# A change to a kernel

A Trainium2 kernel in Tile. Each change is traced through the code before it is run; then its result is given, and at the end why.

## The inputs

From the reference program:

~~~python
D_MODEL = 1024
BATCH = 1
SEQ = 512
DEPTH = 2
GRID_W = 64
CTX_LEN = 256
N_MIXERS = 2
N_HEADS = 16
HEAD_DIM = D_MODEL // N_HEADS
NA_KH = 8
NA_KW = 16
NA_QCB = NA_KW
NA_KCB = 2 * NA_KW
WA_KV_HEADS = 4
WA_GROUPS = N_HEADS // WA_KV_HEADS
WA_WINDOW = 128
WA_BLOCK = 128
D_FF = 2816
FFN_RES = 0.5
ROPE_BASE = 10000.0
N_MOD = 9
ALPHA = (2 * DEPTH) ** 0.25
BETA = (8 * DEPTH) ** -0.25
LN_EPS = 1e-5
NEG_INF = -1e30
N_NA_LAYERS = (DEPTH + 1) // 2
N_WA_LAYERS = DEPTH // 2
kernel_name = "hybrid_natten_swa_macaron_deepnorm"
_drawn_inputs = setup_inputs
def setup_inputs(seed: int = 0) -> dict:
    key = jax.random.key(seed)
    ks = jax.random.split(key, 16)
    f32 = jnp.float32
    dq = N_HEADS * HEAD_DIM
    dkv = WA_KV_HEADS * HEAD_DIM
    def nrm(k, shape, s):
        return jax.random.normal(k, shape, f32) * s
    return {
        "x": nrm(ks[0], (BATCH, SEQ, D_MODEL), 1.0),
        "c": nrm(ks[1], (BATCH, D_MODEL), 1.0),
        "ctx": nrm(ks[2], (BATCH, CTX_LEN, D_MODEL), 1.0),
        "c_ctx": nrm(ks[3], (D_MODEL,), 1.0),
        "w_mod": nrm(ks[4], (DEPTH, D_MODEL, N_MOD * D_MODEL), 0.5 * D_MODEL ** -0.5),
        "b_mod": nrm(ks[5], (DEPTH, N_MOD * D_MODEL), 0.02),
        "ln_g": 1.0 + nrm(ks[6], (DEPTH, 3, D_MODEL), 0.02),
        "ln_b": nrm(ks[7], (DEPTH, 3, D_MODEL), 0.02),
        "ffn_w_in": nrm(ks[8], (DEPTH, 2, D_MODEL, 2 * D_FF), D_MODEL ** -0.5),
        "ffn_w_out": nrm(ks[9], (DEPTH, 2, D_FF, D_MODEL), BETA * D_FF ** -0.5),
        "na_w_qkv": nrm(ks[10], (N_NA_LAYERS, D_MODEL, 3 * dq), D_MODEL ** -0.5),
        "na_w_o": nrm(ks[11], (N_NA_LAYERS, dq, D_MODEL), BETA * dq ** -0.5),
        "na_rpb": nrm(ks[12], (N_NA_LAYERS, N_HEADS, 2 * NA_KH - 1, 2 * NA_KW - 1), 0.1),
        "wa_w_qkv": nrm(ks[13], (N_WA_LAYERS, D_MODEL, dq + 2 * dkv), D_MODEL ** -0.5),
        "wa_w_o": nrm(ks[14], (N_WA_LAYERS, dq, D_MODEL), BETA * dq ** -0.5),
        "wa_sinks": nrm(ks[15], (N_WA_LAYERS, N_HEADS), 0.5),
    }
def setup_inputs(seed=0):
    import zlib
    import numpy as np
    out = dict(_drawn_inputs(seed))
    spreads = {}
    factors = {'ctx': 165.672, 'b_mod': 8.0, 'na_rpb': 58.878, 'wa_sinks': 178.929, 'c_ctx': 3.771}
    for name, (base, spread) in spreads.items():
        noise = np.random.default_rng([zlib.crc32(name.encode()), seed]).standard_normal(out[name].shape)
        drawn = base * np.exp(spread * noise) if base else spread * noise
        out[name] = __import__('jax').numpy.asarray(drawn.astype(out[name].dtype))
    for name, factor in factors.items():
        out[name] = (out[name] * factor).astype(out[name].dtype)
    return out
~~~

## The kernel

This version passes the check below. Parts that the changes do not touch are left out, as marked.

~~~python
import math
from contextlib import ExitStack
import concourse.bass as bass
import concourse.tile as tile
from concourse import mybir
from concourse._compat import with_exitstack
F32 = mybir.dt.float32
F32R = mybir.dt.float32r
BF16 = mybir.dt.bfloat16
I32 = mybir.dt.int32
AF = mybir.ActivationFunctionType
ALU = mybir.AluOpType
AX = mybir.AxisListType
PSUM = bass.MemoryType.PSUM
DRAM = bass.MemoryType.DRAM
P = 128
D = 1024
DT = D // P
NL = 512
NC = 256
NT = NL + NC
FF = 2816
NF = FF // P
NCH = NF // 2
EPS = 1e-5
ALPHA = 4.0 ** 0.25
BIG = 1e30
NH = 16
SLABS = 12
# ... lines 30 to 33 left out
def hybrid_kernel(ctx: ExitStack, tc: tile.TileContext, h0, cc, crow, wmod, wmodt, bmod, lnp, wst,
                  rpbp, nmask, sinks, ropec, rmat, ident, wmask, out):
    nc = tc.nc
    cp = ctx.enter_context(tc.tile_pool(name="cp", bufs=1))
    rp = ctx.enter_context(tc.tile_pool(name="rp", bufs=1))
    wp = ctx.enter_context(tc.tile_pool(name="wp", bufs=1))
    tp = ctx.enter_context(tc.tile_pool(name="tp", bufs=1))
    pp = ctx.enter_context(tc.tile_pool(name="pp", bufs=1, space=PSUM))
    dp = ctx.enter_context(tc.tile_pool(name="dp", bufs=1, space=DRAM))
    banks = {"mm": 2, "s": 2, "c": 2, "t": 1, "o": 1}
    def bank(tag, nm):
        return pp.tile([P, 512], F32, tag=tag, name=nm, bufs=banks[tag])
    def t2(nm, tag="t2"):
        return tp.tile([P, 512], F32, tag=tag, name=nm, bufs={"t2": 6, "ln": 2, "sl": 2}[tag])
# ... lines 48 to 53 left out
    bmod_sb = cp.tile([P, 2, 72], F32, name="bmod_sb")
    nc.scalar.dma_start(bmod_sb[:], bmod[:])
    lnp_sb = cp.tile([P, 2, 6, DT], F32, name="lnp_sb")
# ... lines 57 to 59 left out
    onesd = cp.tile([P, P], F32, name="onesd")
# ... lines 61 to 63 left out
    mod = [cp.tile([P, 72, 2], F32, name=f"mod{i}") for i in range(2)]
# ... lines 65 to 68 left out
    zspare = rp.tile([P, NL], F32, name="zspare")
    uh = [rp.tile([P, NT], F32R, name=f"uh{d}") for d in range(DT)]
    ul = [rp.tile([P, NT], F32R, name=f"ul{d}") for d in range(DT)]
    def zt(d, c0, c1):
        return zl[d][:, c0:c1] if c1 <= NL else z[d][:, c0:c1]
# ... lines 74 to 77 left out
        raw = wp.tile([P, 512], F32, tag="wr", name=f"wr{nm}", bufs=RAWS)
# ... lines 79 to 82 left out
    def split_w(hi, lo, src, mem=None, eng=nc.gpsimd):
# ... lines 84 to 89 left out
    ph, phase_of = {}, [None, ExitStack()]
    def phase(x):
        if phase_of[0] != x:
# ... lines 93 to 95 left out
            ph[x] = phase_of[1].enter_context(tc.tile_pool(name=f"ph{x}", bufs=1, reuse_waits="tile"))
    def wunit(slabs=False, again=None, adding=False):
# ... lines 98 to 101 left out
        for q in range(4):
# ... lines 103 to 105 left out
            if slabs:
                hi, lo = [ph["S"].tile([P, 512], F32R, tag="slab", name=f"w{x}{nm}", bufs=SLABS) for x in "hl"]
            else:
                hi, lo = ring_pair(nm)
            split_w(hi, lo, raw, mem if adding else None)
            hs.append(hi)
            ls.append(lo)
        return hs, ls
    def kw(w, k, c0, c1):
# ... lines 115 to 124 stand in the diff
            mm3(ps, kw(w, kk, m0, m0 + P), [t[kk][:, c0:c1] for t in (uh, ul)], k == 0, k == DT - 1)
    def gemv(layer, ch, pieces, tag):
        nm = f"{layer}_{ch}"
        ps = bank(tag, f"gm{nm}")
# ... lines 129 to 144 left out
    def gemv_bg(layer, ch):
        pieces = []
        for q in range(8):
            t = t2(f"wm{layer}_{ch}_{q}").rearrange("p (a b) -> p a b", a=1)
            nc.sync.dma_start(t[:], wmod[ch, q // 4, :, q % 4:q % 4 + 1, :])
# ... lines 150 to 183 stand in the diff
        while bg and pace[1] >= 1:
            pace[1] -= 1
            if next(bg[0][1], "end") == "end":
                bg.pop(0)
    def mvec(layer, m):
        return mod[layer][:, m * 8:m * 8 + 8, :]
    def derive(layer, ln, mlayer, m, q=None):
        nm = f"{layer}_{ln}_{mlayer}_{m}_{q}"
        sl = slice(0, DT) if q is None else slice(q * 2, q * 2 + 2)
        n = sl.stop - sl.start
        sc = cp.tile([P, n, 2], F32, name=f"sc{nm}")
        nc.vector.tensor_scalar(out=sc[:], in0=mvec(mlayer, m + 1)[:, sl, :], scalar1=1.0, scalar2=None, op0=ALU.add)
        if ln is None:
            return sc, mvec(mlayer, m)[:, sl, :], None, None
        bi = cp.tile([P, n, 2], F32, name=f"bi{nm}")
        g = lnp_sb[:, 0, layer * 3 + ln, :]
        b = lnp_sb[:, 1, layer * 3 + ln, :]
        nc.vector.tensor_tensor(out=bi[:], in0=sc[:], in1=b[:, :, None].broadcast_to([P, DT, 2]), op=ALU.mult)
        nc.vector.tensor_tensor(out=bi[:], in0=bi[:], in1=mvec(mlayer, m), op=ALU.add)
        nc.vector.tensor_tensor(out=sc[:], in0=sc[:], in1=g[:, :, None].broadcast_to([P, DT, 2]), op=ALU.mult)
        ag = cp.tile([P, DT], F32, name=f"ag{nm}")
        ab = cp.tile([P, DT], F32, name=f"ab{nm}")
        nc.vector.tensor_scalar(out=ag[:], in0=g, scalar1=ALPHA, scalar2=None, op0=ALU.mult)
        nc.vector.tensor_scalar(out=ab[:], in0=b, scalar1=ALPHA, scalar2=None, op0=ALU.mult)
        return sc, bi, ag, ab
    def gate(layer, m, w):
        gt = cp.tile([P, DT, 2], F32, name=f"gt{layer}_{m}")
        nc.vector.tensor_scalar(out=gt[:], in0=mvec(layer, m), scalar1=w, scalar2=None, op0=ALU.mult)
        return gt
# ... lines 213 to 216 left out
    def mod_out(nm, d, c0, c1, st, prm, rm=False, dd=None):
# ... lines 218 to 220 left out
        zs = zt(d, c0, c1)
        s1, s2 = sc[:, dd, st:st + 1], bi[:, dd, st:st + 1]
# ... lines 223 to 225 left out
            uf = gp.tile([P, 256], F32, tag="gs", name=f"uf{nm}_{d}", bufs=6)
# ... lines 227 to 230 left out
        uo, uv, lo, zv = uh[d][:, c0:c1], uf[:, :n], ul[d][:, c0:c1], zs
# ... lines 232 to 238 left out
        return hi, nc.vector.tensor_tensor(out=lo, in0=uv, in1=uo.bitcast(F32), op=ALU.subtract)
    def keep(d, c0, c1, prm, rm=False):
        zs = zt(d, c0, c1)
        if rm:
            room = zspare[:] if d == 0 else z[d - 1][:, 0:NL]
            nc.gpsimd.tensor_scalar(out=rowm(room), in0=rows(zs), scalar1=prm[2][:, d:d + 1], scalar2=prm[3][:, d:d + 1],
                                    op0=ALU.mult, op1=ALU.add)
            zl[d] = room
        elif prm[2] is None:
            nc.gpsimd.tensor_scalar(out=zs, in0=zs, scalar1=ALPHA, scalar2=0.0, op0=ALU.mult, op1=ALU.add)
        else:
            nc.gpsimd.tensor_scalar(out=zs, in0=zs, scalar1=prm[2][:, d:d + 1], scalar2=prm[3][:, d:d + 1],
                                    op0=ALU.mult, op1=ALU.add)
    def behind(x, y):
# ... lines 253 to 261 stand in the diff
        nc.vector.tensor_scalar(out=y.bitcast(I32), in0=ve.bitcast(I32), scalar1=-0.5, scalar2=float(0x5F3759DF),
                                op0=ALU.mult, op1=ALU.add)
        for _ in range(3):
            nc.vector.tensor_tensor(out=t, in0=ve, in1=y, op=ALU.mult)
            nc.vector.scalar_tensor_tensor(out=t, in0=t, scalar=-0.5, in1=y, op0=ALU.mult, op1=ALU.mult)
            last_rstd[0] = nc.vector.scalar_tensor_tensor(out=y, in0=t, scalar=1.5, in1=y, op0=ALU.add, op1=ALU.mult)
# ... lines 268 to 274 stand in the diff
        a = src(0, accs[0])
        for d in range(1, split):
            add(nc.gpsimd, accs[0], a, src(d, None))
            a = accs[0]
        a = src(split, part)
        for d in range(split + 1, DT):
            if d == DT - 1:
                add(nc.vector, part, a, accs[0])
            add(nc.vector, accs[1] if d == DT - 1 else part, a, src(d, None))
            a = part
        return accs[1]
    def spread(nm, y, n, tag):
# ... lines 287 to 292 stand in the diff
        nj = n // P
        pm = bank(tags[0], f"pm{nm}")[:, :n]
        for d in range(DT):
            nc.tensor.matmul(pm, onesd[:], zt(d, c0, c1), start=d == 0, stop=d == DT - 1)
        pv = bank(tags[1], f"pv{nm}")
        nc.tensor.matmul(pv[:, :nj], idn[:], zero[:, :nj], start=True, stop=False)
        for d in range(DT):
            zs = center(d, c0, c1, pm)
            sq = t2(f"sq{nm}_{d}", "ln")[:, :n]
# ... lines 302 to 305 left out
        ve = tp.tile([P, 4], F32, tag="ve", name=f"ve{nm}", bufs=2)[:, :nj]
        nc.vector.tensor_scalar(out=ve, in0=pv[:, :nj], scalar1=EPS, scalar2=None, op0=ALU.add)
        pr, _ = spread(nm, rstd(nm, ve, nj), n, tags[2])
        def norm(d):
            return nc.vector.tensor_tensor(out=zt(d, c0, c1), in0=zt(d, c0, c1), in1=pr, op=ALU.mult)
        return norm
    prev_ln, kept = [None], []
# ... lines 313 to 341 stand in the diff
            if d >= 2:
                behind(x, done[d - 2][0])
# ... lines 344 to 353 stand in the diff
    def ffn(nm, groups, gt, mid, post, units=(), opened={}, head=None, apart=None):
        units = list(units)
        head = head or groups
        def unit(slabs=False):
            return units.pop(0) if units else wunit(slabs)
        def av(w, f, g, gh, gl, ps=None, k0=0):
            c0, c1, st = g
            n = c1 - c0
            if ps:
                pa, pv = ps
# ... lines 364 to 371 stand in the diff
            nc.scalar.copy(gh[:, c0:c1], pv[:, :n])
            nc.vector.tensor_tensor(out=gl[:, c0:c1], in0=pv[:, :n], in1=gh[:, c0:c1].bitcast(F32), op=ALU.subtract)
        turn = [0]
# ... lines 375 to 389 stand in the diff
            return t[:, 0:nb * 256].rearrange("p (a s b) -> p s a b", s=2, b=P)[:, h]
# ... lines 391 to 405 stand in the diff
            op(nc.vector, x1, x1, (ul[j], 1), ALU.add)
            op(nc.vector, x1, x1, (ul[j], 0), ALU.subtract)
# ... lines 408 to 432 stand in the diff
            for j in range(4):
                for x, t in enumerate((uh, ul)):
                    nc.sync.dma_start(half(t[j], 1).bitcast(F32), saved[x, j].rearrange("p (a b) -> p a b", b=P))
# ... lines 436 to 454 left out
        def seven(un, u, gh, gl):
# ... lines 456 to 463 left out
            def op(out, x, y, o=ALU.add):
                last[0] = nc.vector.tensor_tensor(out=out, in0=x, in1=y, op=o)
# ... lines 466 to 470 left out
            va, vb = [ph["T"].tile([P, 384], F32, tag=f"y{i}", name=f"y{i}{un}", bufs=2 - i)[:, 0:n2] for i in range(2)]
# ... lines 472 to 489 left out
            op(x, va, x, ALU.subtract)
            finish(x, sa, 0)
            tick()
# ... lines 493 to 501 stand in the diff
            if not r and 0 < ci < NCH - 2:
                phase("T")
                pace[0] = each * weight[ci] / (4 if ci < s0 else 14)
# ... lines 505 to 511 stand in the diff
                    w = wunit(again=u, adding=True)
                    if ci == NCH - 3:
# ... lines 514 to 516 left out
                for i in range(2):
                    seven(f"{nm}_{ci}_{i}", wpos[0] + i, *gs[i])
                    while i == 0 and late_downs:
                        late_downs.pop()()
                late_downs.append(lagging)
# ... lines 522 to 535 stand in the diff
            cn = f"r{ci[1]}" if r else f"{ci}"
            gs = [[gp.tile([P, NT], F32R, tag="gs", name=f"g{x}{nm}_{cn}_{i}", bufs=6) for x in "hl"] for i in range(2)]
# ... lines 538 to 549 stand in the diff
                dn(b)
                post(1)
# ... lines 552 to 554 left out
            elif ci == NCH - 1:
                avs((a, 0), (a, 1))
                dn(a)
                avs((b, 0), (b, 1))
# ... lines 559 to 569 stand in the diff
                dn(a)
                dn(b)
# ... lines 572 to 575 left out
    def wo_pairs(nm, w, os, groups, gt, tags, base=0):
        for c0, c1, st in groups:
            for d in range(DT):
                pd = bank(tags[d % len(tags)], f"po{nm}_{c0}_{d}")[:, :c1 - c0]
# ... lines 580 to 585 stand in the diff
        if evq[0] % 2:
            nc.scalar.copy(out, in_)
        else:
            nc.vector.tensor_copy(out, in_)
    def slab(nm):
        return ph["S"].tile([P, NT], F32R, tag="slab", name=nm, bufs=SLABS)
    LOW, HIGH = slice(0, 64), slice(64, 128)
    def stack_q(q0, q1, c0, c1, src, scale):
        for q, hi, lo in ((q0, LOW, HIGH), (q1, HIGH, LOW)):
# ... lines 595 to 606 left out
    def v_tiles(nm, w, js=range(NT // P), tags=("mm",)):
        res = []
        for j in js:
# ... lines 610 to 615 stand in the diff
        return res
    def vtile(nm):
        return ph["S"].tile([P, 256], F32, tag="v", name=nm, bufs=9)
    def transpose(nm, p, order, tags):
        trq[0] += 1
        pt = bank(tags[trq[0] % len(tags)], f"tp{nm}")
        for j, s in enumerate(order):
            nc.tensor.transpose(pt[:, j * P:(j + 1) * P], p[:, s * P:(s + 1) * P], idn[:])
        n = len(order) * P
        evac(p[:, :n], pt[:, :n])
        return p
# ... lines 627 to 633 stand in the diff
    def scale_p(p, r):
        nc.gpsimd.tensor_scalar(out=p, in0=p, scalar1=r, scalar2=0.0, op0=ALU.mult, op1=ALU.add)
    def small(tag, nm):
        return tp.tile([P, 2], F32, tag=tag, name=nm, bufs=4)
# ... lines 638 to 644 left out
    def bias_tables():
        for r in range(8):
            behind(nc.sync.dma_start(xd[:, r], rpbp[:, :, 7 - r:15 - r]), loaded[0])
# ... lines 648 to 654 stand in the diff
            qk = [[slab(f"n{x}{qd}_{pr}") for x in ("q0", "q1", "k0", "k1", "l0", "l1")] for pr in range(2)]
            def half(pr, c0, c1, again=None):
                if ws[pr] is None or again is not None:
                    ws[pr] = wunit(again=again)
                sl = qk[pr]
# ... lines 660 to 671 stand in the diff
                vt = v_tiles(f"n{qd}", wv, range(4), ("mm", "c"))
                half(0, NL, NT, i0)
                half(1, NL, NT, i0 + 1)
                vt += v_tiles(f"n{qd}", wv, range(4, 6), ("mm", "c"))
# ... lines 676 to 689 left out
        def lat(qd, pr, st, oh, ol, cbs=range(4)):
# ... lines 691 to 695 left out
                nb = gp.tile([P, 3, 256], F32, tag="gs", name=f"nb{hh}_{cbs[0]}", bufs=6)
# ... lines 697 to 705 left out
            for cb in cbs:
                pts = []
                qc = slice(cb * P, (cb + 1) * P)
                for h in range(2):
# ... lines 710 to 716 left out
                    nc.vector.tensor_tensor_reduce(out=ps[:, 0:256], in0=ps[:, 0:256], in1=nbs[h][:, (0, 1, 1, 2)[cb], :],
                                                   scale=1.0, scalar=BIG, op0=ALU.add, op1=ALU.min, accum_out=m[:, 1:2])
# ... lines 719 to 722 left out
                    scale_p(p[:], l[:, 0:1])
                    pts.append(transpose(nm, p, range(4), ("t", "c")))
# ... lines 725 to 730 stand in the diff
            qk, vt, mx = st
            sl = qk[pr]
# ... lines 733 to 755 left out
            return [[gp.tile([P, NT], F32R, tag="gs", name=f"o{x}{qd}_{pr}", bufs=6) for x in "hl"] for pr in range(2)]
        st = proj(0)
        for qd in range(3):
            os = o_tiles(qd)
# ... lines 760 to 762 left out
            st = proj(qd + 1)
            if qd < 2:
                wo_pairs(f"n{qd}", wunit(), os, g2, gt, ("c", "mm"))
# ... lines 766 to 775 stand in the diff
            cself(3, pr, st, *room[2][pr])
        lat3(0, 0)
# ... lines 778 to 781 left out
        wo3(0)
        lat3(1, 0)
# ... lines 784 to 796 stand in the diff
            nc.sync.dma_start(t[:], ropec[:, i, :])
            rc.append(t)
# ... lines 799 to 801 left out
        def rope(nm, ps, scale):
# ... lines 803 to 808 left out
            nc.gpsimd.tensor_tensor(out=qe[:], in0=qe[:], in1=rc[0][:], op=ALU.mult)
            nc.vector.tensor_tensor(out=sn[:], in0=qe[:], in1=sn[:], op=ALU.add)
# ... lines 811 to 822 stand in the diff
            qs = []
# ... lines 824 to 829 stand in the diff
            return qs
        qs = proj(0)
        for i in range(2):
            ps = bank("mm", f"wkc{i}")
# ... lines 834 to 840 stand in the diff
            po = bank("o", f"wo{s}_{bs[0]}")
            def sink(h):
                return nsink[:, hd + 4 * h:hd + 4 * h + 1]
            for b in bs:
# ... lines 845 to 849 left out
                split = nw + NC > 512
# ... lines 851 to 884 left out
                for h in range(2):
# ... lines 886 to 889 left out
                    else:
                        nc.vector.tensor_tensor(out=lh, in0=lh, in1=le[:, h:h + 1], op=ALU.add)
                    nc.vector.reciprocal(lh, lh)
# ... lines 893 to 902 stand in the diff
                    return t[:, (kp * 2 + h) * 64:(kp * 2 + h + 1) * 64]
# ... lines 904 to 909 stand in the diff
            return [[gp.tile([P, NT], F32R, tag="gs", name=f"wo{x}{u}_{i}", bufs=6) for x in "hl"] for i in range(2)]
        for u in range(3):
            os = o_tiles(u)
            for i in range(2):
                attn(u * 2 + i, qs[i], *[t[:, 0:NL] for t in os[i]])
            qs = proj(u + 1)
            wo_pairs(f"w{u}", wunit(), os, [(0, NL, 0)], gt, ("mm",))
        os = o_tiles(3)
# ... lines 918 to 927 stand in the diff
    first, opened = [], []
    def open_av():
# ... lines 930 to 933 left out
        for (c0, c1, _), ps in zip(g2, opened[f]):
# ... lines 935 to 938 left out
    with tc.tile_pool(name="pre", bufs=1) as fp:
# ... lines 940 to 962 left out
        step_av(3, 0)
        step_av(3, 1)
# ... lines 965 to 1012 stand in the diff
    return w.reshape(DT, P, 256).transpose(1, 0, 2).reshape(P, 2048)
def _r_unit(w):
# ... lines 1015 to 1034 left out
        for ci in range(NCH):
# ... lines 1036 to 1040 left out
    wq = na_w_qkv[0]
    for qd in range(4):
        for pr in range(2):
# ... lines 1044 to 1051 left out
    wq = wa_w_qkv[0]
# ... lines 1053 to 1069 left out
    for v, cb in enumerate((0, 1, 3)):
# ... lines 1071 to 1080 left out
    rm = np.zeros((P, P), f)
# ... lines 1082 to 1097 left out
def kernel(**inputs):
# ... lines 1099 to 1106 left out
    for name in _NAMES:
        a = _np.ascontiguousarray(lay[name])
        arrays[f"in_{name}_dram"] = a
        args.append(nc.dram_tensor(f"in_{name}_dram", a.shape, _mybir.dt.from_np(a.dtype), kind="ExternalInput").ap())
    args.append(nc.dram_tensor("out_0_dram", (P, DT, NL), F32, kind="ExternalOutput").ap())
# ... lines 1112 to 1115 left out
~~~

## The check

Each version is built for the chip and then run in the instruction-level simulator with its race detector on. The run must end, and the outputs must be finite and agree with the reference within bounds. A version can fail by a data race, a semaphore race, a deadlock, NaN or inf, wrong values, a read of memory that it has not written, or a refusal by the build. The simulator fills memory that was never written with NaN and refuses most reads of bytes that still belong to an earlier tile. Tile gives a tile its slot at its first write; tiles of one tag take their slots in the order in which the code first writes them, while other ready work may be reordered; a deadlock over slots is found when the kernel is built.

## Change 1, to the kernel above

~~~diff
--- before.py
+++ after.py
@@ -115,10 +115,14 @@
         return [t[k // 2][:, k % 2 * 256 + c0:k % 2 * 256 + c1] for t in w]
     def rw(w, i, c0, c1):
         return [t[c0 // 256][:, i * 256 + c0 % 256:i * 256 + c0 % 256 + c1 - c0] for t in w]
+    last_pe, agenda = [None], {}
+    def at(point):
+        for f in agenda.pop(point, ()):
+            f()
     def mm3(ps, a, b, first, last):
         nc.tensor.matmul(ps, a[0], b[0], start=first, stop=False)
         nc.tensor.matmul(ps, a[0], b[1], start=False, stop=False)
-        nc.tensor.matmul(ps, a[1], b[0], start=False, stop=last)
+        last_pe[0] = nc.tensor.matmul(ps, a[1], b[0], start=False, stop=last)
     def mmk(ps, w, m0, c0, c1, k0=0):
         for k in range(DT):
             kk = (k + k0) % DT
@@ -150,34 +154,41 @@
             pieces.append(t)
         gemv(layer, ch, pieces, "o")
     bg, last, last_exp, wtq = [], [None], [None], [0]
-    def gemv_dve(layer, t0, t1, streams=(0, 1)):
-        acc = tp.tile([P, 48, 2, 2], F32, tag="gacc", name=f"ga{layer}_{t0}", bufs=1)[:, 0:t1 - t0]
-        def products(t, half, cb):
+    def gemv_dve(layer, *ranges):
+        def products(t, half, cb, out):
             wtq[0] += 1
-            w = zspare if wtq[0] % 3 == 0 else ph["T"].tile([P, 512], F32, tag="wt", name=f"wt{layer}_{t}_{half}", bufs=2)
+            nm = f"wt{layer}_{t}_{half}"
+            if phase_of[0] != "T":
+                w = t2(nm)
+            else:
+                w = zspare if wtq[0] % 3 == 0 else ph["T"].tile([P, 512], F32, tag="wt", name=nm, bufs=2)
             nc.sync.dma_start(w[:], wmodt[layer, t, half])
-            for st in streams:
+            for st in sorted(out):
                 junk = t2(f"jk{layer}_{t}_{half}_{st}", "ln")
                 x = nc.vector.tensor_tensor_reduce(out=junk[:], in0=w[:], in1=cb[st], scale=1.0, scalar=0.0,
-                                                   op0=ALU.mult, op1=ALU.add, accum_out=acc[:, t - t0, half, st:st + 1])
+                                                   op0=ALU.mult, op1=ALU.add, accum_out=out[st])
                 behind(x, last[0])
                 yield
         def steps():
-            for half in range(2):
-                cb = {}
-                for st in streams:
-                    nm = f"cb{layer}_{t0}_{half}_{st}"
-                    t = t2(nm, "ln")
-                    nc.sync.dma_start(t[:], crow[st, half:half + 1, :].broadcast_to([P, 512]))
-                    cb[st] = bank("ot"[st], nm)[:]
-                    behind(nc.scalar.activation(cb[st], t[:], AF.Silu), last_exp[0])
-                for t in range(t0, t1):
-                    yield from products(t, half, cb)
-            n = len(streams)
-            nc.vector.tensor_tensor(out=acc[:, :, 0, 0:n], in0=acc[:, :, 0, 0:n], in1=acc[:, :, 1, 0:n], op=ALU.add)
-            nc.vector.tensor_tensor(out=mod[layer][:, t0:t1, 0:n], in0=acc[:, :, 0, 0:n],
-                                    in1=bmod_sb[:, layer, t0:t1, None].broadcast_to([P, t1 - t0, n]), op=ALU.add)
-        bg.append((2 * len(streams) * (t1 - t0), steps()))
+            cb, now = {}, None
+            for i, (t0, t1, streams) in enumerate(ranges):
+                acc = tp.tile([P, 48, 2, 2], F32, tag="gacc", name=f"ga{layer}_{t0}", bufs=1)[:, 0:t1 - t0]
+                for half in ((0, 1), (1, 0))[i % 2]:
+                    if half != now:
+                        now, cb = half, {}
+                        for st in streams:
+                            nm = f"cb{layer}_{t0}_{half}_{st}"
+                            t = t2(nm, "ln")
+                            nc.sync.dma_start(t[:], crow[st, half:half + 1, :].broadcast_to([P, 512]))
+                            cb[st] = bank("ot"[st], nm)[:]
+                            behind(nc.scalar.activation(cb[st], t[:], AF.Silu), last_exp[0])
+                    for t in range(t0, t1):
+                        yield from products(t, half, cb, {st: acc[:, t - t0, half, st:st + 1] for st in streams})
+                n = len(streams)
+                nc.vector.tensor_tensor(out=acc[:, :, 0, 0:n], in0=acc[:, :, 0, 0:n], in1=acc[:, :, 1, 0:n], op=ALU.add)
+                nc.vector.tensor_tensor(out=mod[layer][:, t0:t1, 0:n], in0=acc[:, :, 0, 0:n],
+                                        in1=bmod_sb[:, layer, t0:t1, None].broadcast_to([P, t1 - t0, n]), op=ALU.add)
+        bg.append((sum(2 * len(st) * (t1 - t0) for t0, t1, st in ranges), steps()))
     pace = [0.0, 0.0]
     def tick():
         pace[1] += pace[0]
@@ -253,9 +264,9 @@
         if y is not None and x.ins.engine == y.ins.engine:
             tc.add_manual_dep(x.ins, y.ins.name, mybir.DependencyInfo(
                 mybir.DependencyClass.NoSync, mybir.DependencyReason.DATA), reason="order")
-    last_rstd = [None]
+    last_rstd, hold = [None], [None]
     def add(eng, out, a, b):
-        behind(eng.tensor_tensor(out=out, in0=a, in1=b, op=ALU.add), last_rstd[0])
+        behind(eng.tensor_tensor(out=out, in0=a, in1=b, op=ALU.add), hold[0])
     def rstd(nm, ve, n, room=None):
         y, t = [tp.tile([P, 4], F32, tag=x, name=f"{x}{nm}", bufs=2)[:, :n] for x in "yt"]
         t = t if room is None else room
@@ -268,7 +279,7 @@
         return y
     def center(d, c0, c1, pm):
         zs = zt(d, c0, c1)
-        behind(nc.vector.tensor_tensor(out=zs, in0=zs, in1=pm, op=ALU.subtract), last_rstd[0])
+        behind(nc.vector.tensor_tensor(out=zs, in0=zs, in1=pm, op=ALU.subtract), hold[0])
         return zs
     def total(nm, n, src, split, part):
         accs = [t2(f"{nm}_{i}")[:, :n] for i in range(2)]
@@ -287,6 +298,7 @@
         pr = bank(tag, f"pr{nm}")
         for j in range(n // P):
             x = nc.tensor.matmul(pr[:, j * P:(j + 1) * P], y[:, j:j + 1].broadcast_to([P, P]), idn[:], start=True, stop=True)
+            behind(x, last_pe[0])
         return pr[:, :n], x
     def layer_norm_pe(nm, c0, c1, tags):
         n = c1 - c0
@@ -313,29 +325,35 @@
     def layer_norm(nm, c0, c1, tag):
         n = c1 - c0
         nj = n // P
-        bk = bank(tag, f"pm{nm}")
-        pm = bk[:, 0:n]
-        part = bk[:, 256:256 + n] if n <= 256 else bank("t", f"pp{nm}")[:]
-        acc = total(f"as{nm}", n, lambda d, acc: zt(d, c0, c1), 4, part)
-        nc.tensor.matmul(pm, onesd[:], acc, start=True, stop=True)
-        def square(d, acc):
-            zs = center(d, c0, c1, pm)
-            sq = acc if acc is not None else t2(f"sq{nm}_{d}", "ln")[:, :n]
-            nc.scalar.activation(sq, zs, AF.Square)
-            return sq
-        acc = total(f"aq{nm}", n, square, 3, part)
-        pv = bank(tag, f"pv{nm}")
-        for j in range(nj):
-            x = nc.tensor.matmul(pv[:, j:j + 1], acc[:, j * P:(j + 1) * P], onesd[:, 0:1], start=True, stop=True)
-            behind(x, prev_ln[0])
-        ve = pv[:, 8:8 + nj]
-        nc.vector.tensor_scalar(out=ve, in0=pv[:, :nj], scalar1=EPS, scalar2=None, op0=ALU.add)
-        pr, prev_ln[0] = spread(nm, rstd(nm, ve, nj, pv[:, 16:16 + nj]), n, tag)
+        v = {}
+        def sums():
+            v["bk"] = bk = bank(tag, f"pm{nm}")
+            v["part"] = bk[:, 256:256 + n] if n <= 256 else bank("t", f"pp{nm}")[:]
+            v["acc"] = total(f"as{nm}", n, lambda d, acc: zt(d, c0, c1), 4, v["part"])
+        def centers():
+            pm = v["bk"][:, 0:n]
+            behind(nc.tensor.matmul(pm, onesd[:], v["acc"], start=True, stop=True), last_pe[0])
+            def square(d, acc):
+                zs = center(d, c0, c1, pm)
+                sq = acc if acc is not None else t2(f"sq{nm}_{d}", "ln")[:, :n]
+                nc.scalar.activation(sq, zs, AF.Square)
+                return sq
+            v["acc"] = total(f"aq{nm}", n, square, 3, v["part"])
+        def variance():
+            pv = bank(tag, f"pv{nm}")
+            for j in range(nj):
+                x = nc.tensor.matmul(pv[:, j:j + 1], v["acc"][:, j * P:(j + 1) * P], onesd[:, 0:1], start=True, stop=True)
+                behind(x, prev_ln[0])
+                behind(x, last_pe[0])
+            ve = pv[:, 8:8 + nj]
+            nc.vector.tensor_scalar(out=ve, in0=pv[:, :nj], scalar1=EPS, scalar2=None, op0=ALU.add)
+            v["y"] = rstd(nm, ve, nj, pv[:, 16:16 + nj])
+        def spreading():
+            v["pr"], prev_ln[0] = spread(nm, v["y"], n, tag)
         def norm(d):
-            return nc.vector.tensor_tensor(out=zt(d, c0, c1), in0=zt(d, c0, c1), in1=pr, op=ALU.mult)
-        return norm
-    def ln_mod(nm, c0, c1, st, prm, rm, tag):
-        norm = layer_norm(nm, c0, c1, tag)
+            return nc.vector.tensor_tensor(out=zt(d, c0, c1), in0=zt(d, c0, c1), in1=v["pr"], op=ALU.mult)
+        return [sums, centers, variance, spreading], norm
+    def mods(nm, norm, c0, c1, st, prm, rm):
         done = []
         for d in range(DT):
             x = norm(d)
@@ -344,10 +362,6 @@
             if d >= 3:
                 behind(x, done[d - 3][1])
             done.append(mod_out(nm, d, c0, c1, st, prm, rm))
-        kept.append(lambda: [keep(d, c0, c1, prm, rm) for d in range(DT)])
-    def flush():
-        while kept:
-            kept.pop(0)()
     def accumulate(pd, d, c0, c1, st, gt):
         last[0] = nc.vector.scalar_tensor_tensor(out=zt(d, c0, c1), in0=pd, scalar=gt[:, d, st:st + 1], in1=zt(d, c0, c1),
                                        op0=ALU.mult, op1=ALU.add)
@@ -364,8 +378,10 @@
             else:
                 pa = bank("mm", f"pa{nm}_{f}_{c0}")
                 mmk(pa[:, :n], w, 0, c0, c1, k0)
+                at(f"pa{nm}_{f}_{c0}")
                 pv = bank("c", f"pv{nm}_{f}_{c0}")
                 mmk(pv[:, :n], w, P, c0, c1, k0)
+                at(f"pv{nm}_{f}_{c0}")
             sl = t2(f"sl{nm}_{f}_{c0}", "sl")
             nc.scalar.activation(sl[:, :n], pa[:, :n], AF.Silu)
             last[0] = nc.vector.tensor_tensor(out=pv[:, :n], in0=pv[:, :n], in1=sl[:, :n], op=ALU.mult)
@@ -375,15 +391,18 @@
         def next_bank(nm):
             turn[0] += 1
             return bank(("mm", "s", "c")[turn[0] % 3], nm)
-        def down(w, ci, gs, g, spread):
+        def down(w, ci, gs, g, spread, tags="sst"):
             c0, c1, st = g
             for d in range(DT):
                 pn = f"pd{nm}_{ci}_{c0}_{d}"
-                pd = (next_bank(pn) if spread else bank("sst"[d % 3], pn))[:, :c1 - c0]
+                pd = (next_bank(pn) if spread else bank(tags[d % 3], pn))[:, :c1 - c0]
                 for i in range(2):
                     mm3(pd, rw(w, i, d * P, (d + 1) * P), [t[:, c0:c1] for t in gs[i]], i == 0, i == 1)
                 accumulate(pd, d, c0, c1, st, gts[0])
-        gts = []
+                at(pn)
+                if thin[0]:
+                    tick()
+        gts, thin = [], [False]
         nb = groups[-1][1] // 256
         n2 = nb * P
         def half(t, h):
@@ -391,15 +410,18 @@
         def as_half(t):
             return t.rearrange("p (a b) -> p a b", b=P)
         ts = [[[None, None] for _ in range(4)] for _ in range(3)]
+        paced = nb == 3
         def op(eng, out, a, b, o):
             a, b = [half(y[0], y[1]).bitcast(F32) if isinstance(y, tuple) else as_half(y) for y in (a, b)]
-            behind(eng.tensor_tensor(out=as_half(out), in0=a, in1=b, op=o), last[0])
+            x = eng.tensor_tensor(out=as_half(out), in0=a, in1=b, op=o)
+            if paced:
+                behind(x, last[0])
         def save(saved):
             for j in range(4):
                 for x, t in enumerate((uh, ul)):
                     nc.sync.dma_start(saved[x, j].rearrange("p (a b) -> p a b", b=P), half(t[j], 1).bitcast(F32))
         def sums(j):
-            x1, x2 = [bank("s", f"x{nm}_{j}_{i}")[:, 0:n2] for i in range(2)]
+            x1, x2 = [bank("s", f"x{nm}_{j}_{i}")[:, 0:n2] if paced else t2(f"x{nm}_{j}_{i}")[:, 0:n2] for i in range(2)]
             x3 = t2(f"x{nm}_{j}_2")[:, 0:n2]
             k = j + 4
             op(nc.vector, x1, (uh[j], 1), (uh[j], 0), ALU.subtract)
@@ -408,25 +430,23 @@
             op(nc.gpsimd, x3, (uh[k], 1), (uh[j], 1), ALU.subtract)
             op(nc.gpsimd, x3, x3, (ul[k], 1), ALU.add)
             op(nc.gpsimd, x3, x3, (ul[j], 1), ALU.subtract)
-            def split(i, x):
+            op(nc.vector, x2, (uh[k], 1), x1, ALU.subtract)
+            op(nc.vector, x2, x2, (ul[k], 1), ALU.add)
+            for i, x in enumerate((x1, x2, x3)):
                 hi, lo = [ph["T"].tile([P, 384], F32R, tag=f"T{i}{j}{y}", name=f"T{nm}_{i}_{j}{y}", bufs=1)[:, 0:n2] for y in "hl"]
                 nc.scalar.copy(hi, x)
-                behind(nc.vector.tensor_tensor(out=lo, in0=x, in1=hi.bitcast(F32), op=ALU.subtract), last[0])
+                y = nc.vector.tensor_tensor(out=lo, in0=x, in1=hi.bitcast(F32), op=ALU.subtract)
+                if paced:
+                    behind(y, last[0])
                 ts[i][j] = [as_half(hi), as_half(lo)]
-            op(nc.vector, x2, (uh[k], 1), x1, ALU.subtract)
-            op(nc.vector, x2, x2, (ul[k], 1), ALU.add)
-            split(0, x1)
-            split(1, x2)
-            split(2, x3)
         def fourth():
             for j in range(4):
-                x = bank("s", f"x{nm}_{j}_3")[:, 0:n2]
+                x = t2(f"x{nm}_{j}_4")[:, 0:n2]
                 k = j + 4
-                ys = [t2(f"x{nm}_{j}_{i}")[:, 0:n2] for i in (4, 5)]
-                for i, t in enumerate((uh, ul)):
-                    nc.gpsimd.tensor_tensor(out=as_half(ys[i]), in0=ts[1][j][i].bitcast(F32), in1=half(t[k], 0).bitcast(F32),
-                                            op=ALU.subtract)
-                nc.vector.tensor_tensor(out=x, in0=ys[0], in1=ys[1], op=ALU.add)
+                for i, (a, b, o) in enumerate(((ts[1][j][0], half(uh[k], 0), ALU.subtract), (ts[1][j][1], half(ul[k], 0), ALU.subtract))):
+                    y = x if i == 0 else t2(f"x{nm}_{j}_5")[:, 0:n2]
+                    nc.gpsimd.tensor_tensor(out=as_half(y), in0=a.bitcast(F32), in1=b.bitcast(F32), op=o)
+                nc.vector.tensor_tensor(out=x, in0=x, in1=y, op=ALU.add)
                 nc.scalar.copy(half(uh[j], 1), as_half(x))
                 nc.vector.tensor_tensor(out=half(ul[j], 1), in0=as_half(x), in1=half(uh[j], 1).bitcast(F32), op=ALU.subtract)
         def restore(saved):
@@ -493,9 +513,9 @@
         if mid is not None:
             mid()
         gts.append(gt())
-        late_downs, js = [], [1, 2, 3]
+        late_downs, js = [], []
         s0 = 3 if opened else 2
-        weight = [0] + [1.3] * (s0 - 2) + [0.7 * (s0 - 2)] + [1.0] * (NCH - 2 - s0)
+        weight = [0] + [1.0] * (s0 - 2) + [0] + [1.0] * (NCH - 2 - s0) + [1.2] * (s0 - 1)
         each = sum(n + 1 for n, _ in bg) / (sum(weight) - 0.1)
         for ci in list(range(NCH)) + [("r", NCH - 2)]:
             r = isinstance(ci, tuple)
@@ -505,7 +525,9 @@
                 if ci == s0 - 1:
                     saved = dp.tile([2, 4, P, n2], F32, name=f"sv{nm}")
                     save(saved)
-                    sums(0)
+                    js = list(range(4))
+                    for _ in range(1 if paced else 4):
+                        sums(js.pop(0))
             if not r and s0 <= ci < NCH - 2:
                 gs = [[gp.tile([P, NT], F32R, tag="gs", name=f"g{x}{nm}_{ci}_{i}", bufs=6) for x in "hl"] for i in range(2)]
                 def lagging(ci=ci, gs=gs, u=wpos[0] + 2):
@@ -522,14 +544,13 @@
                 wpos[0] += 3
                 if ci == NCH - 3:
                     late_downs.pop()()
-                if ci == NCH - 3:
-                    pace[0] = 1
-                    while bg:
-                        tick()
                 continue
             if ci == NCH - 2:
                 phase("S")
             late = ci == NCH - 2
+            thin[0] = bool(bg) and NCH - 2 <= (0 if r else ci) < NCH - 3 + s0
+            if thin[0]:
+                pace[0] = each * 1.2 / 10
             if late:
                 again = wpos[0]
             w = [wunit(again=again + i) if r else unit(i == 2 and (ci == NCH - 1 or ci == 0 and apart is not None)) for i in range(3)]
@@ -538,12 +559,17 @@
             def avs(*todo):
                 for g, i in todo:
                     av(w[i], f"{cn}_{i}", g, *gs[i], opened.get((i, g)) if ci == 0 else None, 4 if late else 0)
-                    if not r and 0 < ci < s0:
+                    if thin[0] or not r and 0 < ci < s0:
                         tick()
                     if not r and ci == s0 - 1 and js:
                         sums(js.pop(0))
             def dn(g):
-                down(w[2], cn, gs, g, not r and 0 < ci < NCH - 2)
+                down(w[2], cn, gs, g, thin[0] or not r and 0 < ci < NCH - 2, "sss" if ci == 0 and apart else "sst")
+                if thin[0] and ci == NCH - 4 + s0:
+                    pace[0] = 1
+                    while bg:
+                        tick()
+                thin[0] = thin[0] and bool(bg)
             a, b = groups
             if r:
                 avs((b, 0), (b, 1))
@@ -559,11 +585,8 @@
                 post(0)
                 dn(b)
             elif ci == 0 and apart:
-                apart()
-                avs((head[0], 0), (head[0], 1))
-                dn(head[0])
-                avs(*[(g, i) for g in head[1:] for i in range(2)])
-                for g in head[1:]:
+                for g in head:
+                    avs((g, 0), (g, 1))
                     dn(g)
             else:
                 avs(*([(g, i) for g in head for i in range(2)] if ci == 0 else [(a, 0), (b, 0), (a, 1), (b, 1)]))
@@ -580,6 +603,7 @@
                 for i in range(2):
                     mm3(pd, rw(w, i, d * P, (d + 1) * P), [t[:, c0 - base:c1 - base] for t in os[i]], i == 0, i == 1)
                 accumulate(pd, d, c0, c1, st, gt)
+                at(f"po{nm}_{c0}_{d}")
     evq, trq = [0], [0]
     def evac(out, in_):
         evq[0] += 1
@@ -610,6 +634,7 @@
             ps = bank(tags[j % len(tags)], f"v{nm}_{j}")
             for k in range(DT):
                 mm3(ps[:, :256], [t[k][:, j * P:(j + 1) * P] for t in (uh, ul)], kw(w, k, 0, 256), k == 0, k == DT - 1)
+            at(f"v{nm}_{j}")
             vt = vtile(f"vt{nm}_{j}")
             evac(vt[:], ps[:, :256])
             res.append(vt)
@@ -627,7 +652,7 @@
     def pv_mm(po, terms):
         for i, t in enumerate(terms):
             for h in range(2):
-                nc.tensor.matmul(po[64 * h:64 * h + 64, :], t[h][0], t[h][1], start=i == 0, stop=i == len(terms) - 1)
+                last_pe[0] = nc.tensor.matmul(po[64 * h:64 * h + 64, :], t[h][0], t[h][1], start=i == 0, stop=i == len(terms) - 1)
     def split_o(oh, ol, po):
         nc.scalar.copy(oh, po)
         nc.vector.tensor_tensor(out=ol, in0=po, in1=oh.bitcast(F32), op=ALU.subtract)
@@ -648,7 +673,7 @@
         for h in range(NH):
             nc.sync.dma_start(yd[h], xd[h].rearrange("r c e -> r (c e)")[:, None, :].broadcast_to([8, 16, RW * 8]))
     KS = [0, 64, 192, 256]
-    def na_mixer(gt, ctx_ln, post):
+    def na_mixer(gt):
         def proj(qd):
             i0 = wpos[0]
             ws = [None, None]
@@ -660,12 +685,13 @@
                 tag = "c" if qd == 0 and pr else "mm"
                 ps = bank(tag, f"pq{qd}_{pr}_{c0}")[:, :c1 - c0]
                 mmk(ps, ws[pr], 0, c0, c1)
+                at(f"pq{qd}_{pr}_{c0}")
                 stack_q(*sl[0:2], c0, c1, ps, -0.125)
                 ps = bank(tag, f"pk{qd}_{pr}_{c0}")[:, :c1 - c0]
                 mmk(ps, ws[pr], P, c0, c1)
+                at(f"pk{qd}_{pr}_{c0}")
                 stack_k(*sl[2:6], c0, c1, ps)
             if qd == 0:
-                ctx_ln()
                 half(0, 0, NL)
                 half(1, 0, NL)
                 wv = wunit()
@@ -725,6 +751,7 @@
                 tl = (vt[0:2], mx[0:2], mx[1:3], vt[2:4])[cb] + vt[4:6]
                 pv_mm(po[:, qc], [[(vcols(t, pr, h), pts[h][:, j * P:(j + 1) * P]) for h in range(2)]
                                   for j, t in enumerate(tl)])
+                at(f"o{qd}_{pr}_{cb}")
             c = slice(cbs[0] * P, (cbs[-1] + 1) * P)
             split_o(oh, ol, po[:, c])
         def cself(qd, pr, st, oh, ol):
@@ -766,10 +793,11 @@
         w2, w3 = wunit(), wunit()
         pieces = [t[:, NL:NT] for t in uh + ul]
         room = [[pieces[i * 4 + pr * 2:i * 4 + pr * 2 + 2] for pr in range(2)] for i in range(3)]
+        room[1] = [[t[d][:, 256:512] for t in (uh, ul)] for d in range(2)]
         def wo2(i):
-            wo_pairs(f"n2_{i}", w2, os, g3[i:i + 1], gt, ("c", "mm"))
+            wo_pairs(f"n2_{i}", w2, os, g3[i:i + 1], gt, ("c", "mm") if i == 0 else ("c",))
         def wo3(i):
-            wo_pairs(f"n3_{i}", w3, room[i], g3[i:i + 1], gt, ("c", "mm"), g3[i][0])
+            wo_pairs(f"n3_{i}", w3, room[i], g3[i:i + 1], gt, ("c", "mm") if i == 0 else ("c", "s"), g3[i][0])
         def lat3(i, pr):
             lat(3, pr, st, *room[i][pr], range(2 * i, 2 * i + 2))
         def c3(pr):
@@ -784,13 +812,12 @@
         wo2(1)
         wo2(2)
         lat3(1, 1)
-        post(0)
         wo3(2)
         wo3(1)
     mkb = cp.tile([P, 2, P], BF16, name="mkb")
     idb = cp.tile([P, P], BF16, name="idb")
     nc.vector.tensor_copy(idb[:], idn[:])
-    def wa_mixer(gt, ctx_ln, post):
+    def wa_mixer(gt):
         rc = []
         for i in range(2):
             t = gp.tile([P, NL], F32, tag="gs", name=f"rc{i}", bufs=6)
@@ -811,12 +838,12 @@
             return sn
         iv = wpos[0]
         vt = v_tiles("w", wunit(), range(4), ("mm", "c"))
-        ctx_ln()
         w = wunit()
         ks = [[slab(f"wk{x}_{i}") for x in ("0", "1", "l0", "l1")] for i in range(2)]
         for i in range(2):
-            ps = bank("mm", f"wk{i}")
+            ps = bank("s", f"wk{i}")
             mmk(ps[:], w, i * P, 0, NL)
+            at(f"wk{i}")
             stack_k(*ks[i], 0, NL, rope(f"k{i}", ps, 1.0))
         def proj(u):
             w = wunit()
@@ -824,6 +851,7 @@
             for i in range(2):
                 ps = bank("mm", f"wq{u}_{i}")
                 mmk(ps[:], w, i * P, 0, NL)
+                at(f"wq{u}_{i}")
                 sl = [slab(f"wq{u}_{i}_{x}") for x in range(2)]
                 stack_q(*sl, 0, NL, rope(f"q{u}_{i}", ps, -0.125), 1.0)
                 qs.append(sl)
@@ -834,7 +862,7 @@
             mmk(ps[:, :NC], w, i * P, NL, NT)
             stack_k(*ks[i], NL, NT, ps[:, :NC])
         vt += v_tiles("w", wunit(again=iv), range(4, 6), ("mm", "c"))
-        def attn(s, q, oh, ol, bs=range(4)):
+        def attn(s, q, oh, ol, bs=range(4), tags=("t", "mm")):
             kp = s // 4
             k = ks[kp]
             hd = kp * 8 + s % 4
@@ -893,10 +921,10 @@
                     scale_p(es[h], lh)
                     if split:
                         scale_p(ec[:, h * 256:(h + 1) * 256], lh)
-                    transpose(f"w{nm}_{h}", es[h], range(es[h].shape[1] // P), ("t", "mm"))
+                    transpose(f"w{nm}_{h}", es[h], range(es[h].shape[1] // P), tags)
                 blocks = [[e[:, j * P:(j + 1) * P] for j in range(e.shape[1] // P)] for e in es]
                 if split:
-                    transpose(f"c{nm}", ec, range(4), ("t", "mm"))
+                    transpose(f"c{nm}", ec, range(4), tags)
                     for h in range(2):
                         blocks[h] += [ec[:, j * P:(j + 1) * P] for j in (2 * h, 2 * h + 1)]
                 def vcols(t, h):
@@ -904,6 +932,7 @@
                 terms = [[(vcols(t, h), blocks[h][j]) for h in range(2)]
                          for j, t in enumerate(vt[k0 // P:k1 // P] + vt[4:6])]
                 pv_mm(po[:, qc], terms)
+                at(f"wo{s}_{b}")
             c = slice(bs[0] * P, (bs[-1] + 1) * P)
             split_o(oh, ol, po[:, c])
         def o_tiles(u):
@@ -918,10 +947,9 @@
         w = wunit()
         for gi, g in enumerate(((0, 256, 0), (256, 512, 0))):
             for i in range(2):
-                attn(6 + i, qs[i], *[t[:, g[0]:g[1]] for t in os[i]], range(2 * gi, 2 * gi + 2))
-                if gi == 1 and i == 1:
-                    post(0)
-            wo_pairs(f"w3_{gi}", w, os, [g], gt, ("mm",) if gi == 0 else ("mm", "s"))
+                attn(6 + i, qs[i], *[t[:, g[0]:g[1]] for t in os[i]], range(2 * gi, 2 * gi + 2),
+                     ("t",) if gi == 1 and i == 1 else ("t", "mm"))
+            wo_pairs(f"w3_{gi}", w, os, [g], gt, ("mm",) if gi == 0 else ("c", "s"))
     g2 = [(0, NL, 0), (NL, NT, 1)]
     g1 = [(0, 256, 0), (256, 512, 0)]
     g3 = g1 + g2[1:]
@@ -965,48 +993,76 @@
     gp = ctx.enter_context(tc.tile_pool(name="gp", bufs=1))
     ctx.callback(lambda: phase_of[1].close())
     cur = {}
-    def lnpost(key, groups, layer, ln, mlayer, m, rm=False, tag="ooo"):
-        def post(gi):
+    def ln(key, gi, g, layer, l, mlayer, m, tag, rm=False, held=True):
+        c0, c1, st = g
+        nm = f"{key}_{gi}"
+        parts, norm = layer_norm(nm, c0, c1, tag)
+        rm = rm and c1 <= NL
+        def part(p):
+            hold[0] = last_rstd[0] if held else None
+            p()
+        def out():
             if key not in cur:
-                cur[key] = derive(layer, ln, mlayer, m)
-            c0, c1, st = groups[gi]
-            ln_mod(f"{key}_{gi}", c0, c1, st, cur[key], rm and c1 <= NL, tag[gi])
-            if gi == len(groups) - 1:
-                flush()
-        return post
+                cur[key] = derive(layer, l, mlayer, m)
+            mods(nm, norm, c0, c1, st, cur[key], rm)
+        def kept():
+            for d in range(DT):
+                keep(d, c0, c1, cur[key], rm)
+        return [lambda p=p: part(p) for p in parts] + [out, kept]
+    def plan(**points):
+        for p, fs in points.items():
+            agenda.setdefault(p, []).extend(fs)
+    fin = []
     def final(gi):
         c0, c1, st = g1[gi]
-        norm = layer_norm_pe("fin_1", c0, c1, ("mm", "s", "mm")) if gi else layer_norm("fin_0", c0, c1, "o")
-        for d in range(DT):
-            norm(d)
-            ot = t2(f"ot{gi}_{d}", "ln" if d < 3 else "t2")[:, :c1 - c0]
-            s1, s2 = lnp_sb[:, 0, 5, d:d + 1], lnp_sb[:, 1, 5, d:d + 1]
-            if gi and d % 2:
-                nc.gpsimd.tensor_scalar(out=ot, in0=zt(d, c0, c1), scalar1=s1, scalar2=s2, op0=ALU.mult, op1=ALU.add)
-            else:
-                nc.scalar.activation(ot, zt(d, c0, c1), AF.Identity, scale=s1, bias=s2)
-            nc.sync.dma_start(out[:, d, c0:c1], ot)
+        def write(norm):
+            for d in range(DT):
+                norm(d)
+                ot = t2(f"ot{gi}_{d}", "ln" if d < 3 else "t2")[:, :c1 - c0]
+                s1, s2 = lnp_sb[:, 0, 5, d:d + 1], lnp_sb[:, 1, 5, d:d + 1]
+                if gi and d % 2:
+                    nc.gpsimd.tensor_scalar(out=ot, in0=zt(d, c0, c1), scalar1=s1, scalar2=s2, op0=ALU.mult, op1=ALU.add)
+                else:
+                    nc.scalar.activation(ot, zt(d, c0, c1), AF.Identity, scale=s1, bias=s2)
+                nc.sync.dma_start(out[:, d, c0:c1], ot)
+        if gi:
+            write(layer_norm_pe("fin_1", c0, c1, ("mm", "s", "mm")))
+        else:
+            parts, norm = layer_norm("fin_0", c0, c1, "o")
+            for p in parts:
+                hold[0] = last_rstd[0]
+                p()
+            write(norm)
     def late_gate():
         for ch in (4, 5):
             gemv_bg(0, ch)
         constants()
-    post0 = lnpost("l0", g2, 0, 0, 0, 3)
-    gemv_dve(0, 24, 72)
-    ffn("0a", g2, lambda: gate(0, 2, 0.5), late_gate, lambda gi: post0(gi) if gi == 0 else None, first,
+    def whole(x, head):
+        return lambda gi: [f() for f in (x[:5] if gi == 0 else head)]
+    l0 = [ln("l0", i, g, 0, 0, 0, 3, "o") for i, g in enumerate(g2)]
+    l1 = [ln("l1", i, g, 0, 1, 0, 6, ("mm", "t", "o")[i], held=False) for i, g in enumerate(g3)]
+    l2 = [ln("l2", i, g, 0, 2, 1, 0, "o") for i, g in enumerate(g2)]
+    l3 = [ln("l3", i, g, 1, 0, 1, 3, "o", True) for i, g in enumerate(g2)]
+    l4 = [ln("l4", i, g, 1, 1, 1, 6, ("mm", "o")[i]) for i, g in enumerate(g1)]
+    gemv_dve(0, (24, 40, (0, 1)), (40, 72, (0, 1)))
+    ffn("0a", g2, lambda: gate(0, 2, 0.5), late_gate, whole(l0[0], l0[1][:1]), first,
         {(f, g): ps for f in range(2) for g, ps in zip(g2, opened[f])})
-    post1 = lnpost("l1", g3, 0, 1, 0, 6, tag="ots")
-    na_mixer(gate(0, 5, 1.0), lambda: post0(1), post1)
-    gemv_dve(1, 0, 24)
-    ffn("0b", g2, lambda: gate(0, 8, 0.5), None, lnpost("l2", g2, 0, 2, 1, 0), head=g3,
-        apart=lambda: [post1(1), post1(2)])
-    gemv_dve(1, 24, 40)
-    gemv_dve(1, 40, 72, (0,))
-    post3 = lnpost("l3", g2, 1, 0, 1, 3, True)
-    ffn("1a", g2, lambda: gate(1, 2, 0.5), None, lambda gi: post3(gi) if gi == 0 else None)
-    post4 = lnpost("l4", g1, 1, 1, 1, 6, tag="to")
-    wa_mixer(gate(1, 5, 1.0), lambda: post3(1), post4)
-    ffn("1b", g1, lambda: gate(1, 8, 0.5), None, final,
-        apart=lambda: post4(1))
+    plan(pq0_0_0=l0[1][1:2], pk0_1_0=l0[1][2:3], vn0_1=l0[1][3:5] + l0[0][5:] + l0[1][5:])
+    plan(pon3_0_0_7=l1[0][:1], o3_0_2=l1[0][1:2], pon2_1_256_7=l1[0][2:3], pon2_2_512_7=l1[0][3:4], o3_1_3=l1[0][4:],
+         pon3_2_512_7=l1[2][:1], pon3_1_256_5=l1[2][1:2], pon3_1_256_7=l1[1][:1])
+    na_mixer(gate(0, 5, 1.0))
+    gemv_dve(1, (0, 24, (0, 1)))
+    plan(pv0b_0_0_0=l1[1][1:2], pv0b_0_1_0=l1[2][2:3], pd0b_0_0_4=l1[2][3:], pd0b_0_0_7=l1[1][2:3], pa0b_0_0_512=l1[1][3:])
+    ffn("0b", g2, lambda: gate(0, 8, 0.5), None, whole(l2[0], l2[1][:1]), head=[g3[0], g3[2], g3[1]], apart=True)
+    gemv_dve(1, (24, 40, (0, 1)), (40, 72, (0,)))
+    plan(pa1a_0_0_0=l2[0][5:], pa1a_0_1_0=l2[1][1:2], pd1a_0_0_1=l2[1][2:3], pd1a_0_0_4=l2[1][3:])
+    ffn("1a", g2, lambda: gate(1, 2, 0.5), None, whole(l3[0], l3[1][:1]), apart=True)
+    plan(vw_3=l3[1][1:2], wk1=l3[1][2:3], wq0_0=l3[1][3:5] + l3[0][5:] + l3[1][5:])
+    plan(wo6_3=l4[0][:1], wo7_2=l4[0][1:2], pow3_1_256_2=l4[0][2:3], pow3_1_256_6=l4[0][3:5], pow3_1_256_7=l4[1][:1])
+    wa_mixer(gate(1, 5, 1.0))
+    plan(pa1b_0_0_0=l4[0][5:], pv1b_0_0_0=l4[1][1:2], pd1b_0_0_3=l4[1][2:3], pd1b_0_0_7=l4[1][3:])
+    ffn("1b", g1, lambda: gate(1, 8, 0.5), None, final, apart=True)
+    assert not agenda, list(agenda)
 def _tokens(a):
     return a.T.reshape(DT, P, -1).transpose(1, 0, 2)
 def _k_unit(w):
~~~

### Trace

1. Hunks in order.
- `at`/`agenda`/`last_pe`: hooks run while code is emitted; `mm3` records its last matmul.
- `gemv_dve`: several ranges; `w` comes from `t2` outside phase "T"; `cb` sits in banks "o"/"t"; `gacc` stays bufs=1.
- `hold` replaces `last_rstd` in `add` and `center`; `spread` gains an order edge.
- `layer_norm` becomes four stages plus `norm`; `ln_mod`/`flush` become `mods` and a `kept` stage.
- `ffn`: `thin` ticks, `tags`, `paced`, sums in `t2` when not paced, `fourth` in SBUF, new weights, bg drain moved past `phase("S")`, `apart` as a flag.
- Mixers: `ctx_ln`/`post` removed, `at` points added, `room[1]` moved to columns 256:512, bank tags changed.
- Driver: `ln`, `plan`, `whole`, final assert.

2. Do all agenda names occur? `wo_pairs("n3_0")` gives `pon3_0_0_7`; `lat` gives `o3_0_2` in `lat3(1,0)` and `o3_1_3` in `lat3(1,1)`; `av` with cn "0", i=1, c0=0 gives `pv0b_0_1_0`; head g3[2] gives `pa0b_0_0_512`; `v_tiles("w")` gives `vw_3`; `attn(7,…)` gives `wo7_2`; `pow3_1_256_6` comes from `w3_1`. `pop` makes each run once. The final assert closes.

3. Stage order against data, l1. Columns 0:256: sums at `pon3_0_0_7`, after the last accumulate of `wo3(0)`; `wo2(0)` is in left-out lines. Centers, variance and spreading follow at `o3_0_2`, `pon2_1_256_7`, `pon2_2_512_7`; out and kept at `o3_1_3`. Context: sums after `wo3(2)`; out and keep at `pd0b_0_0_4`, before head g3[2] runs. Columns 256:512: sums at `pon3_1_256_7`, out and keep at `pa0b_0_0_512`, before head g3[1] is emitted. The head order `[g3[0], g3[2], g3[1]]` is what makes this work.

4. Does l1[0]'s out overwrite attention results? It writes `uh/ul[:,0:256]`. `room[1]` is `uh/ul[d][:,256:512]`, d=0,1; rooms 0 and 2 lie in 512:768. `wo3(1)` reads room 1 with base 256, so 0:256 of each piece, before l1[1]'s out is emitted. Disjoint or ordered by tracked accesses.

5. Other norms. l0[1]'s out at `vn0_1` precedes `half(0, NL, NT, i0)`. l3[1]'s out at `wq0_0` precedes the `wkc` matmuls. l2[1]'s `[3:]` at `pd1a_0_0_4` precedes the context group. l4[1] at `pd1b_0_0_7` precedes the second head of 1b. Each `kept` comes before the first accumulate on its columns: `pa1a_0_0_0` and `pa1b_0_0_0` precede their downs.

6. Bank slots, as stages now hold banks while other code runs. Tag "t" (one slot): l1[1] holds `pm` from `pon3_1_256_7` to `pv0b_0_0_0`. Downs of ci 0 with `apart` use "sss", and no gemv tick occurs at ci 0, so nothing printed takes "t" inside. Tag "o": l1[2] holds it after the last `lat3`; l2[1] and l3[1] hold it from `post(1)` to the next ffn or mixer, ahead of any gemv tick or `attn`. Tag "mm": l1[0] has two slots, while `wo2(1)`, `wo2(2)` use only "c" and `wo3(2)`, `wo3(1)` use "c","s". No cycle.

7. Tag "gs" has 6 slots. In 0b at `pd0b_0_0_4`, four g tiles live. At `pow3_1_256_6`, four os tiles live; the `rc` tiles were last read in `proj(3)`. Fits. Tag "y" (bufs=2) has at most one or two vectors live. One `acc` in `t2` is held across an attention block, leaving five; the block's t2 use is largely left out.

8. Order edges: `behind(x, last_pe[0])`, `hold[0]` and `prev_ln` point at instructions already emitted, so they cannot point forward.

9. Operand legality. GpSimd cannot touch PSUM, by the Trainium skill on PSUM. `fourth` now lets GpSimd write `x`, and `x` is `t2`, SBUF. `x3` stays `t2`. `op(nc.vector, x2, …, x1)` has at most one PSUM input. Arithmetic of `fourth` is (T1hi−uh)+(T1lo−ul), as before.

10. `gemv_dve` ranges. Halves run (0,1) then (1,0); the second range finds `now == 1` and reuses `cb`, whose stream set covers (0,). `acc` halves are both written before the add. mod rows 24:72 of layer 0 finish before `post(0)`: thin runs at ci 9 and 10 with s0=3, and `dn(a)` at ci 10 drains. With s0=2 the drain is at ci 9. `derive` and `gate` therefore find their rows.

11. Can a gemv product straddle `phase("S")`? The old drain stood at NCH-3, before it. Layer 0: 64+128=192 steps; weights 1+0+6+2.4=9.4, so each=193/9.3=20.75. By the end of ci 8 the budget is 7×20.75=145.27, provided each `seven` pair gives 14 ticks as the divisor implies. Step 145 is odd: stream 0 of tile 73. 73%3=1, so `w` is a `ph["T"]` tile. Stream 1 then reads it after `phase("S")` has closed that pool. `if phase_of[0] != "T"` guards only the choice of a new tile, not this one.

12. Is that late read harmful? It is emitted at the first tick of ci 9. At ci 9 `unit(i == 2 and …)` asks for no slab; printed ffn slab use first comes at ci 10. So in code order the read precedes any slab write over those bytes. The read waits on its own DMA and on `last[0]` of ci 9, neither depending on a slab, so there is no cycle. Tile's release of a tile depends on all its accessors, which puts the slab write after the read. Whether an access after the pool's close is refused is decided in left-out builder code; no printed line refuses it.

13. Same for 0b: 96 steps, each=97/8.1=11.98; 0a leaves about 2.08 of pace, so about 85 steps, odd, tile 96+43=139, 139%3=1: again a "T" tile, read once more before slabs. For 1a, the second range has one stream, so each tile is consumed in its own step. `zspare` is used as `w` only in phase "T", and its takeover by l3's `keep` comes after the drain.

14. Remaining: `paced` false in 1b calls all four `sums` at ci 1, after ci 0 finished l4[1]; three `t2` tiles per call turn over in order. `thin` downs use `next_bank` (mm, s, c), so the gemv's "t" bank is not requested. `final(0)` runs its parts in line.

15. Weighing: names, data order, bank slots and engine rules close. The riskiest access is the second-stream read of a phase "T" `wt` tile after `phase("S")`. The releases-depend-on-all-accessors rule, with no slab write before it in code order, closes it on the printed lines. If that rule does not reach a closed pool, the likely result is a stale read, a race or a refusal. The forecast is a pass, with that reserve.

Verdict before the run: it passes the check (chance of passing: 57 in 100).

### Result

The version passed the check. It also gave the right result on a Trainium2 chip.

## Why change 1 passed

A near version deadlocked:

~~~text
DeadlockException: Deadlock detected!
Tile pd0b_9_0_2_16492 (needed by I-16493, InstMatmult from kernel.py::123) is waiting for a slot of tag 't' of pool 'pp' (bufs=1); all of that tag's slots are held by cb1_0_1_1_14691.
Tile pd0b_10_0_3_16750 (needed by I-16751, InstMatmult from kernel.py::123) is waiting for a slot of tag 's' of pool 'pp' (bufs=2); all of that tag's slots are held by pd0b_10_0_0_16726, pd0b_10_0_1_16734.
Tile gh0b_10_1_16614 (needed by I-16724, InstTensorCopy from kernel.py::388) is waiting for a slot of tag 'gs' of pool 'gp' (bufs=6); all of that tag's slots are held by gh0b_10_0_16612, gh0b_9_0_16362, gh0b_9_1_16364, gl0b_10_0_16613, gl0b_9_0_16363, gl0b_9_1_16365.
[cut]
~~~

From that version to this one:

~~~diff
--- before.py
+++ after.py
@@ -549,5 +549,5 @@
                 phase("S")
             late = ci == NCH - 2
-            thin[0] = bool(bg) and NCH - 2 <= (0 if r else ci) < NCH - 4 + s0
+            thin[0] = bool(bg) and NCH - 2 <= (0 if r else ci) < NCH - 3 + s0
             if thin[0]:
                 pace[0] = each * 1.2 / 10
@@ -566,5 +566,5 @@
             def dn(g):
                 down(w[2], cn, gs, g, thin[0] or not r and 0 < ci < NCH - 2, "sss" if ci == 0 and apart else "sst")
-                if thin[0] and ci == NCH - 5 + s0:
+                if thin[0] and ci == NCH - 4 + s0:
                     pace[0] = 1
                     while bg:
~~~

The weak point is the bank "t" that the background gemv holds for its stream-1 vector: `cb[st] = bank("ot"[st], nm)[:]`. Ordinary downs ask for "t" at d = 2 and d = 5 ("sst"), so the gemv must finish in code before one does.

For 0b, NCH = 11 and s0 = 2. The near version has `NCH - 4 + s0` = 9, so 9 <= ci < 9 is never true, and its drain test `ci == NCH - 5 + s0` asks for ci 8, where `thin` is false. The gemv stays unfinished at ci 9. The message matches: `pd0b_9_0_2` waits for "t", held by `cb1_0_1_1`. At 14 ticks per `seven` pair, 0b emits about 84 of the 96 steps by ci 8, and no printed line ticks again in 0b, so the remaining reads of `cb1_0_1_1` are emitted only in 1a, after that down.

Here `NCH - 3 + s0` = 10, so ci 9 is thin. Its down takes `next_bank` (mm, s, c), and after it `ci == NCH - 4 + s0` (9) drains the gemv before a later down asks for "t". For 0a, s0 = 3: thin covers ci 9 and 10, with the drain at 10.

The deciding rule, from the message and the code: a slot of a bufs=1 tag comes free only after its holder's last access, so a new tile of that tag that precedes that access in code order deadlocks the build when the access cannot be scheduled ahead of it, as here, where the late reads carry `behind(x, last[0])`.

The trace in hindsight. Steps 10 and 14 decided it: the drain at ci 9 for s0 = 2, and thin downs that avoid "t". Step 14 named the holder only as the gemv's "t" bank, where step 1 had placed `cb`, and step 15 ranked the phase "T" read higher. Neither step 10 nor step 14 fails. Recounted: 193/9.3 = 20.75, 7 × 20.75 = 145.27, 97/8.1 = 11.98, tiles 73 and 139. Step 11 rests on 14 ticks per `seven` pair, which left-out lines fix. Step 12 left the builder's treatment of a closed pool open; the pass shows no refusal or race for whatever reads occurred, but does not show that the read straddles.

To carry over. When background work holding a single-slot PSUM bank moves to later iterations, evaluate the window and drain conditions for each value of s0, and confirm the last read is emitted before any tile asks for that bank.
